# A change to a kernel

A Trainium2 kernel in raw Bass. Each change is traced through the code before it is run; then its result is given, and at the end why.

## The inputs

From the reference program:

~~~python
D_MODEL = 1024
BATCH = 1
SEQ = 512
DEPTH = 1
GRID_W = 64
CTX_LEN = 256
RET_HEADS = 8
RET_QK_DIM = 64
RET_V_DIM = 128
RET_QK_WIDTH = RET_HEADS * RET_QK_DIM
RET_V_WIDTH = RET_HEADS * RET_V_DIM
CHUNK = 128
ROPE_BASE = 10000.0
FOURIER_GROUPS = 4
FOURIER_GROUP_DIM = 128
FOURIER_WIDTH = FOURIER_GROUPS * FOURIER_GROUP_DIM
Q_OFF = 0
K_OFF = Q_OFF + RET_QK_WIDTH
V_OFF = K_OFF + RET_QK_WIDTH
G_OFF = V_OFF + RET_V_WIDTH
F_OFF = G_OFF + RET_V_WIDTH
IN_COLS = F_OFF + FOURIER_WIDTH
N_BRANCHES = 2
FFN_DIM = 2816
CONV_W = 3
N_MOD = 6
EPS = 1e-6
A_GROUPS = 8
A_WIDTH = 1024
A_GROUP_DIM = A_WIDTH // A_GROUPS
N_HEADS = 16
N_KV_HEADS = 4
HEAD_DIM = 64
B_WIDTH = N_HEADS * HEAD_DIM
KV_WIDTH = N_KV_HEADS * HEAD_DIM
WINDOW = 128
BLOCK = 128
N_EXPERTS = 16
CAPACITY_FACTOR = 2
D_EXPERT = 2048
OFF_U = 0
OFF_VA = OFF_U + A_WIDTH
OFF_Q = OFF_VA + A_WIDTH
OFF_K = OFF_Q + B_WIDTH
OFF_VB = OFF_K + KV_WIDTH
OFF_GATE = OFF_VB + KV_WIDTH
_drawn_inputs = setup_inputs
def setup_inputs(seed=0):
    out = dict(first_inputs(seed))
    for name, value in second_inputs(seed + 1).items():
        if name != "x":
            out[name + "_2"] = value
    return out
def setup_inputs(seed=0):
    import zlib
    import numpy as np
    out = dict(_drawn_inputs(seed))
    spreads = {}
    factors = {'b_mod': 4.787,
     'norm1_w': 4.223,
     'b_branch_gate': 8.0,
     'norm2_w': 3.28,
     'conv_b': 8.0,
     'ctx_2': 8.0,
     'c_ctx_2': 6.144,
     'b_ada_2': 5.752,
     'norm1_g_2': 8.0,
     'b_merge_gate_2': 8.0,
     'gmlp_ln_g_2': 8.0,
     'gmlp_ln_b_2': 8.0,
     'b_spatial_2': 8.0,
     'attn_sink_2': 8.0,
     'w_proj_b_2': 3.289,
     'norm2_g_2': 8.0}
    for name, (base, spread) in spreads.items():
        noise = np.random.default_rng([zlib.crc32(name.encode()), seed]).standard_normal(out[name].shape)
        drawn = base * np.exp(spread * noise) if base else spread * noise
        out[name] = __import__('jax').numpy.asarray(drawn.astype(out[name].dtype))
    for name, factor in factors.items():
        out[name] = (out[name] * factor).astype(out[name].dtype)
    return out
~~~

## The kernel

This version passes the check below. Parts that the changes do not touch are left out, as marked.

~~~python
from contextlib import ExitStack
import numpy as np
import concourse.bass as bass
from concourse import mybir
F32 = mybir.dt.float32
F32R = mybir.dt.float32r
ALU = mybir.AluOpType
ACT = mybir.ActivationFunctionType
AX = mybir.AxisListType
P = 128
D = 1024
KT = D // P
# ... lines 13 to 16 left out
SLOTS = 6
RAW = 3
# ... lines 19 to 23 left out
FFN = 2816
FT = FFN // P
UPN = FFN // 256
# ... lines 27 to 55 left out
PE_MODS = 4
FA_PARTS = ((2, 256, 256), (3, 512, 256), (0, 0, 128), (1, 128, 128))
def turns_before(i, by):
    return sum(min(window(j)[4], ACT_TURNS) if by == "A" else max(window(j)[4] - ACT_TURNS, 0)
               for j in range(i))
class Banks:
    def __init__(self):
        self.tiles, self.where, self.units = [], {}, []
    def add(self, name, by, width=1):
# ... lines 65 to 68 left out
        nth = sum(1 for t in self.tiles if t[1] == by) + 1
# ... lines 70 to 84 left out
def plan_banks():
# ... lines 86 to 92 left out
    def mod_step(tag, c):
        if c:
            b.add((tag, "T", c - 1), "D")
        if c < PE_MODS:
# ... lines 97 to 157 left out
    mod_step("mod2", 0)
    for j in range(UPN):
        for n in range(4):
            b.add(("up", j, n), "D")
        if j:
            mod_step("mod2", j)
    b.add(("mod2", "T", 10), "D")
# ... lines 165 to 169 left out
    b.add(("mod2", "T", 11), "D")
# ... lines 171 to 214 left out
def build_two_blocks(nc, x, c, ctx, c_ctx, w_mod, b_mod, norm1_w, w_in, ret_decay_f, ret_decay_b,
# ... lines 216 to 223 left out
    with es:
# ... lines 225 to 230 left out
        slots, slots_r = zip(*(two_types(f"weights{i}", SLOT) for i in range(SLOTS)))
# ... lines 232 to 236 left out
        cols = sb("cols", 4, P)
        mod_cols, mod_cols2 = sb("mod_cols", 48, 2), sb("mod_cols2", 48, 2)
        scale_a = sb("scale_a", 3, KT)
        sc_pad = sb("sc_pad", KT, 32)
        small = sb("small", 160)
        ps = es.enter_context(nc.psum_tensor("ps", [P, 8 * 512], F32))
        def const(name):
            a, b = CONST[name]
            return cst[:, a:b]
        ident = const("ident")
        eps_col = small[:, 0:1]
        def at(off, *dims, rounded=False):
            n = int(np.prod(dims))
            assert off + n <= AW, (off, n)
            v = (arena_r if rounded else arena)[:, off:off + n]
            if len(dims) == 2:
                v = v.rearrange("p (a b) -> p a b", a=dims[0])
            if len(dims) == 3:
                v = v.rearrange("p (a b c) -> p a b c", a=dims[0], b=dims[1])
            if len(dims) == 4:
                v = v.rearrange("p (a b c d) -> p a b c d", a=dims[0], b=dims[1], c=dims[2])
            return v
        def slot(i, k):
            return slots[i % SLOTS][:, :].rearrange("p (k n) -> p k n", k=k)
        names = """landed0 landed1 landed2 landed3 landed4 landed5 landed6 landed7 chunk_free tile_full freed_a freed_d consts_in
            vecs_in conv_in bcast_in dve_chain pool_chain ones_ready silu_ready mods_ready high_ready low_ready
            loads_turn merged_high merged_low branch_high branch_low act_high act_low h_plain
            h_rounded h4_ready sq_ready sum_ready quarter_high final_ready root_ready ctx_squared x_squared g_quarter recip_ready scaled h_ready rope_cos rope_in q_ready kw_ready
            decay_ready qdec_ready dist_in table_in table_arg table_exp table_ready o_square g_ready
            merged_ready conv_mid gelu_ready act_ready ln_ready ln_stats ln_root ya_ready exp_done
# ... lines 267 to 273 stand in the diff
            w = banks.tiles[banks.where[name]][4]
            k = banks.bank(name)
            return ps[:, k * 512:k * 512 + 512 * w]
        filled = []
        def claim(pe, name):
            for by, count in banks.before(name):
                pe.wait_ge(FREED[by], count)
            return tile(name)
        def fill(name, last):
            assert banks.where[name] == len(filled), name
            filled.append(name)
            last.then_inc(S["tile_full"], 1)
        def wait_full(eng, name):
            eng.wait_ge(S["tile_full"], banks.where[name] + 1)
            return tile(name)
        evacuated = {"A": 0, "D": 0}
        def free(name, by, last):
            _, b, _, nth, _ = banks.tiles[banks.where[name]]
            evacuated[by] += 1
            assert b == by and nth == evacuated[by], name
            if last is None:
                nc.vector.sem_inc(FREED[by], 1)
            else:
                last.then_inc(FREED[by], 1)
        def wait_freed(eng, name):
            _, by, _, nth, _ = banks.tiles[banks.where[name]]
            eng.wait_ge(FREED[by], nth)
        def kmaj(w, n0, n1):
            return w[:, n0:n1].rearrange("(k p) n -> p k n", p=P)
        chunks = []
        chunk_at = {}
        def chunk(name, *parts):
            chunk_at[name] = len(chunks)
            chunks.append(parts)
# ... lines 308 to 326 left out
            chunk(("m1", kind, part, nq), kmaj(w[0], o + 512 * nq, o + 512 * nq + 512))
            if kind == "gate":
                mod1(6 + i)
        def mod2(i):
            chunk(("mod2", i), kmaj(w_ada_2[0], 512 * i, 512 * i + 512))
        for nq in range(2):
            chunk(("out1", nq), kmaj(w_out[0], 512 * nq, 512 * nq + 512))
            mod1(10 + nq)
        for j in range(UPN):
            chunk(("up", j), kmaj(w_up[0], 256 * j, 256 * j + 256),
                  kmaj(w_up[0], FFN + 256 * j, FFN + 256 * j + 256))
            mod2(j)
        for j in range(6):
            part = w_down[0][512 * j:min(512 * j + 512, FFN), :].rearrange("(k p) n -> p k n", p=P)
            if j < 5:
                chunk(("down", j), part)
                if j == 0:
                    mod2(11)
            else:
                chunk(("down", j), part, ctx_2[0].rearrange("(t p) d -> p t d", p=P))
        for i in range(7):
            chunk(("in2", i), kmaj(w_in_2[0], 512 * i, 512 * i + 512))
        for kind, part, nq in MERGE:
            w, o = {("gate", "a"): (w_in_2, 3584), ("gate", "b"): (w_in_2, 3584 + D),
                    ("proj", "a"): (w_proj_a_2, 0), ("proj", "b"): (w_proj_b_2, 0)}[kind, part]
            chunk(("m2", kind, part, nq), kmaj(w[0], o + 512 * nq, o + 512 * nq + 512))
        for nq in range(2):
            chunk(("out2", nq), kmaj(w_out_2[0], 512 * nq, 512 * nq + 512))
        NCH = len(chunks)
# ... lines 356 to 367 stand in the diff
            name = order[split[i]]
            return SLOT // 2 if name == ("down", 5) or name[:3] == ("m1", "proj", "a") else SLOT
        gate_split = split.index(chunk_at["m2", "gate", "a", 0])
        def high_slot(i):
            return HIGH + i % 2
        def next_splits(issued, name):
            n = chunk_at[name]
            ahead = [i for i, m in enumerate(split) if m > n][:1]
            upto = ahead[0] + 1 if ahead and split[ahead[0]] <= n + 2 else len([m for m in split if m <= n])
            todo = range(issued[0], upto)
            issued[0] = max(issued[0], upto)
            return todo
        last_tile = {("down", 5): ("cT2", 3),
                     ("in1", 0): ("qk1", 3), ("in1", 1): ("qk1", 7), ("in1", 2): ("v", 0, 3),
                     ("in1", 3): ("v", 1, 3), ("in1", 4): ("g", 3), ("in1", 5): ("g", 7), ("in1", 6): ("f", 3),
                     ("in2", 0): ("u", 3), ("in2", 1): ("u", 7), ("in2", 2): ("va", 0, 3),
                     ("in2", 3): ("va", 1, 3), ("in2", 4): ("q2", 3), ("in2", 5): ("q2", 7),
                     ("in2", 6): ("vc2", 1)}
        for i in range(12):
            last_tile["mod1", i], last_tile["mod2", i] = ("mod1", i), ("mod2", i)
        for nq in range(2):
            for tag in ("m1", "m2"):
                for part in "ab":
                    for kind in ("gate", "proj"):
                        last_tile[tag, kind, part, nq] = (tag, kind, part, nq, 3)
            last_tile["out1", nq], last_tile["out2", nq] = ("out1", 4 * nq + 3), ("out2", 4 * nq + 3)
        for j in range(UPN):
# ... lines 395 to 402 stand in the diff
            elif order[n] in last_tile:
                sp.wait_ge(S["tile_full"], banks.where[last_tile[order[n]]] + 1)
            else:
                sp.wait_ge(S["chunk_free"], order[n][1] + 1)
        LOOP_FREE = 5
        LAST_BANK = 0 if banks.bank("nf2") >= 4 else 4
        merge_views = {"m1": (at(5120, KT, L), at(13312, KT, L)),
                       "m2": (at(8192, KT, L), at(12288, KT, L))}
        branches = {"m1": ((11264, FG), (0, KT)), "m2": ((0, KT), (4096, KT))}
        branch_views = {t: [at(o, k, L) for o, k in v] for t, v in branches.items()}
        branch_lows = {t: [at(o, k, L, rounded=True) for o, k in v] for t, v in branches.items()}
        norm_tags = ["n1", "nc", "n2", "n3", "nf1", "nc2", "n4", "nf2"]
        sq8 = at(0, KT, L)
        merged_low = {"m1": at(5120, KT, L, rounded=True), "m2": at(8192, KT, L, rounded=True)}
        SUMMED = {2: 0, 3: 1, 4: 2, 6: 3}
        NTH_SQUARES = {2: 0, 3: 1, 4: 2, 6: 3, 7: 4}
        TOKEN_ROOTS = {"n1": 1, "nc": 2, "nc2": 3}
        ctx_sums = small[:, 56:58]
        unused = at(0, TT, D)
        def squares(m, k):
            return at(4096 + 512 * k, L) if norm_tags[m] == "nf1" else sq8[:, k, :]
        final_w = cols[:, 0, V1["final"]:V1["final"] + KT]
        final_root, eps_squared = small[:, 48:56], small[:, 6:7]
        first_in2 = split.index(chunk_at["in2", 0])
        QUARTERS = {("up", 1): 0, ("in2", 0): 2, ("in2", 1): 6}
        root, recip = small[:, 40:44], small[:, 44:48]
        rows_v = at(5120, 4, P)
        m_sbs = [at(5632, 2, L), at(4096, 2, L), at(16384, 2, L)]
        def m_sb(tag, c):
            return m_sbs[2 if tag == "mod2" else 1 if c >= 4 else 0][:, c % 2, :]
        h_high = slots_r[SLOTS - 1][:, :].rearrange("p (k n) -> p k n", k=KT)
# ... lines 434 to 459 left out
        g_split = split.index(chunk_at["in1", 4])
# ... lines 461 to 474 left out
        hc2_slot = high_slot(split.index(chunk_at["in2", 5]))
# ... lines 476 to 512 left out
        chosen = hT[:, 2, :]
        aff = at(17408, TT, NE)
        rt_small = at(17472, 64)
        slot_of = at(17536, TT, NE)
        top8 = at(17600, 8)
        route_bias = rt_small[:, 16:32]
        perm_cols = rt_small[:, 32:48].rearrange("p (v r j) -> p v r j", v=2, r=2)
        slot_w = rt_small[:, 48:50]
        hmid = hT[:, 0:4, :].rearrange("p a b -> p (a b)")
        hmid_t = hT[:, 4:8, :].rearrange("p a b -> p (a b)").rearrange("p (k n) -> p k n", k=16)
        out_sb = at(0, TT, D)
        decay = small[:, 8:24]
        sink = small[:, 24:40]
        ea = small[:, 64:80]
        lg = small[:, 80:96]
        qcol = small[:, 96:108].rearrange("p (a b) -> p a b", a=3)
        ctxw = small[:, 112:144].rearrange("p (d t h) -> p d t h", d=2, t=CT)
        nsink = small[:, 64:80]
        neg_m, den, sink_e, rden, sink_t = (small[:, 80 + 8 * j:88 + 8 * j].rearrange("p (b r) -> p b r", b=2)
                                            for j in range(5))
        tops = small[:, 120:124].rearrange("p (b g) -> p b g", b=2)
        negmean = at(17536, 8)
        block = es.enter_context(nc.Block())
        @block.sync
        def _(sp):
            sp.dma_start(cst[:, :], consts).then_inc(S["consts_in"], 16)
            def early_load(name):
                i, src = early[name]
                k, w = src.shape[1], src.shape[2]
# ... lines 542 to 548 stand in the diff
                sl = n % RAW
                src = chunks[n]
                if len(src) == 1 or src[0].shape[2] == D:
                    o = 0
                    for part in src:
                        k, w = part.shape[1], part.shape[2]
                        sp.dma_start(slots[sl][:, o:o + k * w].rearrange("p (k n) -> p k n", k=k),
                                     part).then_inc(S[f"landed{sl}"], 16)
                        o += k * w
                else:
                    v = slot(sl, 8)
                    sp.dma_start(v[:, :, 0:256], src[0]).then_inc(S[f"landed{sl}"], 16)
                    sp.dma_start(v[:, :, 256:512], src[1]).then_inc(S[f"landed{sl}"], 16)
                if order[n] == ("in1", 0):
                    early_load(("mod1", 2))
                if order[n] == ("mod1", 3):
                    early_load("ctx")
                    for k, v in enumerate((ret_decay_f[0], ret_decay_b[0])):
                        sp.dma_start(small[:, 8 + 8 * k:16 + 8 * k], v.partition_broadcast(P)).then_inc(S["bcast_in"], 16)
                    sp.dma_start(small[:, 24:40], attn_sink_2[0].partition_broadcast(P)).then_inc(S["bcast_in"], 16)
            def load(it, m):
                e, step = 2 * it + m % 2, m // 2 % STEPS
                if m < 4 * STEPS:
                    w = (w_exp_gate_2, w_exp_up_2)[m // (2 * STEPS)]
                    src = w[0, e, 256 * step:256 * step + 256, :].rearrange("(p r) n -> p (r n)", r=2)
                else:
                    src = w_exp_down_2[0, e, 512 * step:512 * step + 512, :].rearrange("(p r) n -> p (r n)", r=4)
                sp.dma_start(eslots[m % ESLOTS][:, :], src).then_inc(S[f"landed{m % ESLOTS}"], 16)
            sp.wait_ge(S["tile_full"], banks.where["m2", "proj", "b", 1, 3] + 1)
            load(0, SLOTS)
            for n in range(NCH - RAW, NCH):
                wait_spent(sp, n)
                load(0, n % RAW)
            for i in sorted(range(len(split) - 2, len(split)), key=high_slot):
                wait_spent(sp, split[i])
                load(0, high_slot(i))
            load(0, SLOTS - 1)
            load(0, SLOTS + 1)
# ... lines 587 to 590 left out
            for t in range(TT):
                for hh in range(2):
                    wait_freed(sp, ("ot", t, hh))
                sp.dma_start(out[0, t * P:(t + 1) * P, :], out_sb[:, t, :]).then_inc(S["stored"], 16)
            sp.wait_ge(S["stored"], 16 * TT)
        @block.tensor
        def _(pe):
            def parts_of(cname, kt=KT):
                if chunk_at[cname] in split:
                    i = split.index(chunk_at[cname])
                    pe.wait_ge(S["low_ready"], i + 1)
                    sl = chunk_at[cname] % RAW, high_slot(i)
                    low, high = (slots_r[q][:, 0:split_words(i)].rearrange("p (k n) -> p k n", k=kt) for q in sl)
# ... lines 604 to 666 left out
            def mod_turn(tag, c):
                if c >= PE_MODS:
                    pe.wait_ge(S["mod_summed"], summed_mods(tag, c))
# ... lines 670 to 681 left out
            def mod_step(tag, c):
                if c:
                    mod_turn(tag, c - 1)
                if c >= PE_MODS:
                    return
                w = slot(landed(pe, (tag, c)), KT)
# ... lines 688 to 760 left out
            w = slot(landed(pe, "x"), TT)
# ... lines 762 to 770 left out
            w = slot(landed(pe, "ctx"), TT)
# ... lines 772 to 845 left out
            for g in range(FG):
                for m in range(2):
                    t = claim(pe, ("fa", g, m))
                    for k, c0, n in FA_PARTS:
                        pe.wait_ge(S["f_ready"], 1 if k >= 2 else 2)
# ... lines 851 to 864 left out
            mod_step("mod2", 0)
            for j in range(UPN):
                if j == 0:
                    first_tiles(("up", 0), [("up", 0, n) for n in range(4)], h_parts, "h_ready", 2 * KT)
                else:
                    feature_tiles(("up", j), [("up", j, n) for n in range(4)], h_parts)
                if j:
                    mod_step("mod2", j)
            mod_turn("mod2", 10)
# ... lines 874 to 888 left out
            def context():
                w = slot(chunk_at["down", 5] % RAW, 4)
# ... lines 891 to 896 left out
            mod_turn("mod2", 11)
# ... lines 898 to 905 left out
            pe.wait_ge(S["stage2_in"], 16 * 4)
# ... lines 907 to 1017 left out
                    att_values(i - 2)
            pe.wait_ge(S["pv_free"], UNITS)
            merge("m2")
            out_proj("out2", "m2", 6, "n4")
            for k in range(6, KT):
                route_step(k)
                norm_step(6, "n4", L, k)
            def turn_tokens(t, hh):
                turn(("ht", t, hh), [(k * P, xT[:, 4 * hh + k, t * P:(t + 1) * P]) for k in range(4)])
            for t, hh in ((0, 0), (0, 1)):
                turn_tokens(t, hh)
            pe.wait_ge(S["aff_ready"], 1)
            a = claim(pe, "affT")
            for t in range(TT):
                last = pe.transpose(a[0:NE, t * P:(t + 1) * P], aff[:, t, :], ident)
            fill("affT", last)
            for t in range(1, TT):
                for hh in range(2):
                    turn_tokens(t, hh)
            pe.wait_ge(S["mods_ready"], 3)
            v = claim(pe, "perm")[:, 0:16].rearrange("p (v r j) -> p v r j", v=2, r=2)
            for r in range(2):
                for g in range(2):
                    for i, src in enumerate((scale_a[:, 2, g:KT:2], mod_cols2[:, 24 + g:24 + KT:2, 0])):
                        last = pe.matmul(v[64 * g:64 * g + 64, i, r, :], ident[:, r:P:2], src, start=True, stop=True)
            fill("perm", last)
            pe.wait_ge(S["rank_ready"], 1)
            a = claim(pe, "slotT")
            for t in range(TT):
                last = pe.transpose(a[:, t * NE:(t + 1) * NE], rank[0:NE, t * P:(t + 1) * P], ident[0:NE, 0:NE])
# ... lines 1048 to 1054 stand in the diff
            def bank(b, n=1):
                return ps[:, b * 512:(b + n) * 512]
            def gather(it, steps=range(STEPS)):
                pe.wait_ge(S["sel_ready"], it + 1)
                for j in steps:
                    for r in range(2):
                        d = 2 * j + r
                        for t in range(TT):
                            last = pe.matmul(bank(6, 2)[:, d * P:(d + 1) * P],
                                             h2_tok[:, t, 256 * j + r:256 * j + 256:2],
                                             sels[it % 2][:, t, :], start=(t == 0), stop=(t == TT - 1))
                        if d % 4 == 3:
                            last.then_inc(S["xe_full"], 1)
            def widen(it, j, first, full):
                if first == 0 and j == 0:
                    pe.wait_ge(S["xe_low"], it + 1)
                if first == 0 and j == 2:
                    pe.wait_ge(S["xe_high"], it + 1)
                wa, wb = expert_chunk(it, first + 2 * j, 2), expert_chunk(it, first + 2 * j + 1, 2)
                b0 = 0 if first == 0 else 4
                for r in range(2):
                    start, stop = j + r == 0, j == STEPS - 1 and r == 1
                    for n in range(FQ):
                        la = pe.matmul(bank(b0 + n)[0:64, :], xe[:, 2 * j + r, 0:64],
                                       wa[:, r, n * 512:(n + 1) * 512], start=start, stop=stop)
                        lb = pe.matmul(bank(b0 + n)[64:128, :], xe[:, 2 * j + r, 64:128],
                                       wb[:, r, n * 512:(n + 1) * 512], start=start, stop=stop)
                        if stop and n < FQ - 1:
                            lb.then_inc(full, 1)
# ... lines 1084 to 1152 left out
        def _(act_e):
# ... lines 1154 to 1192 left out
            def prepare(name):
                for i in next_splits(issued, name):
                    sl = landed(act_e, order[split[i]])
                    if i >= 2:
                        wait_spent(act_e, split[i - 2])
# ... lines 1198 to 1200 left out
                    A(slots_r[high_slot(i)][:, 0:n], slots[sl][:, 0:n], ACT.Copy).then_inc(S["high_ready"], 1)
            def mod_load(tag, c):
                n = chunk_at[tag, c]
                wait_spent(act_e, n - RAW)
                act_e.dma_start(slot(n % RAW, KT), chunks[n][0]).then_inc(S[f"landed{n % RAW}"], 16)
            def half_high(kind, i, q):
                at_split = split.index(chunk_at[kind, i])
                if q == 0:
                    landed(act_e, (kind, i))
                    wait_spent(act_e, split[at_split - 2])
                c = slice(q * SLOT // 2, (q + 1) * SLOT // 2)
                A(slots_r[high_slot(at_split)][:, c], slots[split[at_split] % RAW][:, c], ACT.Copy).then_inc(
# ... lines 1213 to 1234 left out
            def merge_gates(tag, vi):
                for i, (kind, part, nq) in enumerate(MERGE):
                    if tag == "m1" and i in (1, 2, 3, 7):
                        mod_load("mod1", 10 if i == 7 else 6 + i)
# ... lines 1239 to 1302 left out
            A(ea, decay, ACT.Exp).then_inc(S["decay_exp"], 1)
            act_e.wait_ge(S["decay_ready"], 1)
            for d in range(2):
                for t in range(CT):
                    c0 = CONST["age"][0] + 2 * d + t
                    A(ctxw[:, d, t, :], lg[:, 8 * d:8 * d + 8], ACT.Exp, scale=cst[:, c0:c0 + 1]).then_inc(
                        S["decay_exp"], 1)
# ... lines 1310 to 1332 left out
            def g_high(q):
                if q == 0:
                    landed(act_e, ("in1", 4))
                    wait_spent(act_e, split[g_split - 2])
# ... lines 1337 to 1340 left out
                A(slots_r[high_slot(g_split)][:, c], slots[split[g_split] % RAW][:, c], ACT.Copy).then_inc(
# ... lines 1342 to 1381 left out
            mod_load("mod1", 5)
            prepare(("in1", 6))
            for t in range(2):
                copy_out(("f", t), f_tok[:, t, :])
            mod_load("mod1", 6)
            for g in range(FG):
                for m in range(2):
                    if g == 0 and m == 0:
                        act_e.wait_ge(S["g_ready"], 8)
                    copy_out(("fa", g, m), fa[:, g, m, :])
            merge_gates("m1", 0)
            prepare(("out1", 0))
            def between_out1(k):
                if k == 0:
                    mod_load("mod1", 11)
                if k == 3:
                    prepare(("out1", 1))
                if k == 6:
                    act_e.wait_ge(S["mod_summed"], summed_mods("mod1", 11))
                    mod_silu(3)
                    A(small[:, 1:2], eps_col, ACT.Sqrt)
                    mod_load("mod2", 0)
            norm_squares(2, "n2", xT, L, lambda k: wait_freed(act_e, ("out1", k)), after=between_out1)
            act_e.wait_ge(S["mods_ready"], 2)
            norm_affine(2, hT, L, lambda k: scale_a[:, 2, k:k + 1], lambda k: mod_cols[:, 24 + k, 0:1],
                        h_parts[0], 2)
            half_high("up", 1, 0)
            half_high("up", 1, 1)
            issued[0] += 1
            mod_rows("mod2", 0)
            def round_act(k):
# ... lines 1413 to 1420 stand in the diff
                    if j:
                        act_e.wait_ge(S["act_ready"], 2 * (j - 1) + 1 + n % 2)
                    A(conv[:, n, :], t, ACT.Identity, bias=cols[:, 2, 44 + f:45 + f],
                      scale=cols[:, 1, 44 + f:45 + f]).then_inc(S["conv_mid"], 1)
                    if n == 0:
                        prepare(("up", j))
                for n in range(2):
                    wait_freed(act_e, ("up", j, n))
                    A(gelu_a[:, n, :], conv[:, n, :], ACT.Gelu_apprx_tanh).then_inc(S["gelu_ready"], 1)
                if 0 < j < PE_MODS:
                    mod_rows("mod2", j)
# ... lines 1432 to 1438 stand in the diff
                if j < 5:
                    prepare(("down", j))
            def first_high(q):
                if q == 0:
                    landed(act_e, ("in2", 0))
                    wait_spent(act_e, split[first_in2 - 2])
                c = slice(q * SLOT // 4, (q + 1) * SLOT // 4)
                A(slots_r[high_slot(first_in2)][:, c], slots[split[first_in2] % RAW][:, c], ACT.Copy).then_inc(
                    S["quarter_high"], 1)
                if q == 3:
                    act_e.wait_ge(S["quarter_high"], QUARTERS["in2", 0] + 4)
                    act_e.sem_inc(S["high_ready"], 1)
            issued[0] = first_in2 + 1
            c_tok2 = slots[landed(act_e, ("down", 5))][:, 2 * D:4 * D].rearrange("p (t d) -> p t d", t=CT)
            act_e.wait_ge(S["chunk_free"], 1)
            token_squares(c_tok2, ctx_sums, range(CT)).then_inc(S["ctx_squared"], 1)
            act_e.wait_ge(S["mods_ready"], 3)
            A(final_root, final_root, ACT.Sqrt, bias=eps_col).then_inc(S["final_ready"], 1)
            first_high(0)
            first_high(1)
            act_e.wait_ge(S["final_ready"], 1)
            square_tiles(3, xT, L, lambda k: wait_freed(act_e, ("down", k)),
                         scale=lambda k: final_root[:, k:k + 1], after=lambda k: first_high(k + 2) if k < 2 else None)
            for k in range(0, KT // 2, 2):
                copy_out(("cT2", k), hc2[:, 2 * k:2 * k + 2, :].rearrange("p a b -> p (a b)"))
            norm_root(3, "n3", L, bias=eps_squared)
            norm_affine(3, hT, L, lambda k: scale_a[:, 0, k:k + 1], lambda k: mod_cols2[:, k, 0:1],
                        h_parts[0], 3)
            half_high("in2", 1, 0)
# ... lines 1468 to 1506 left out
            def att_exp(i, p):
                kv, n, _, _, nb = window(i)
                act_e.wait_ge(S["nm_ready"], 2 * i + p + 1)
                for g in range(2):
# ... lines 1511 to 1513 left out
                    if j >= 6:
# ... lines 1515 to 1517 left out
                        act_e.wait_ge(S["at_full"], sum(window(x)[4] for x in range(before)) + upto)
# ... lines 1519 to 1526 left out
            def att_keep(i, u):
                act_e.wait_ge(S["at_full"], sum(window(x)[4] for x in range(i)) + u + 1)
                A(prob_ts[i % 2][:, 512 * u:512 * u + 512], ps[:, (6 + u % 2) * 512:(7 + u % 2) * 512],
                  ACT.Copy).then_inc(S["at_kept_a"], 1)
            def gate_high(q):
                if q == 0:
                    landed(act_e, order[split[gate_split]])
                    wait_spent(act_e, split[gate_split - 2])
                    wait_full(act_e, ("vc2", CT - 1))
                c = slice(q * SLOT // 4, (q + 1) * SLOT // 4)
                last = A(slots_r[high_slot(gate_split)][:, c], slots[split[gate_split] % RAW][:, c], ACT.Copy)
# ... lines 1538 to 1600 left out
        def _(ve):
# ... lines 1602 to 1609 left out
            def prepare(name):
                for i in next_splits(issued, name):
                    sl, n = split[i] % RAW, split_words(i)
                    ve.wait_ge(S["high_ready"], i + 1)
                    ve.tensor_tensor(slots_r[sl][:, 0:n], slots[sl][:, 0:n],
                                     slots_r[high_slot(i)][:, 0:n].bitcast(F32), ALU.subtract).then_inc(
                        S["low_ready"], 1)
            def half_low(kind, i, q):
                at_split = split.index(chunk_at[kind, i])
                ve.wait_ge(S["quarter_high"], QUARTERS[kind, i] + q + 1)
                c = slice(q * SLOT // 2, (q + 1) * SLOT // 2)
                sl = split[at_split] % RAW
                last = ve.tensor_tensor(slots_r[sl][:, c], slots[sl][:, c],
# ... lines 1623 to 1630 left out
            def mod_sum(tag, c):
                w = slot(landed(ve, (tag, c)), KT)
                acc = m_sb(tag, c)
                for k in range(KT):
                    if k == 0:
                        ve.wait_ge(S["silu_ready"], 2 if tag == "mod1" else 4)
                        if c >= 2 and (tag, c) not in (("mod1", 4), ("mod1", 5)):
                            wait_full(ve, (tag, "T", c - 2))
                        last = ve.tensor_scalar(acc, w[:, 0, :], sc_pad[:, 0, 0:1], None, ALU.mult)
                    else:
                        last = ve.scalar_tensor_tensor(acc, w[:, k, :], sc_pad[:, k, 0:1], acc, ALU.mult, ALU.add)
                    if k < KT - 1:
                        link(last)
                    else:
                        last.then_inc(S["mod_summed"], 1)
            def mod_columns(tag, c):
# ... lines 1647 to 1649 left out
                if c >= PE_MODS:
# ... lines 1651 to 1655 left out
            def mod_scales(tag, which):
                cc, vi = (mod_cols, 0) if tag == "mod1" else (mod_cols2, 3)
                for i in which:
# ... lines 1659 to 1662 left out
                    if tag == "mod2" and i == 0:
# ... lines 1664 to 1727 left out
            def merged_tiles(tag):
                for i, (kind, part, nq) in enumerate(MERGE):
                    p = "ab".index(part)
                    prepare((tag, kind, part, nq))
                    if tag == "m1" and i < 4:
                        mod_sum("mod1", 6 + i)
# ... lines 1734 to 1751 left out
                if tag == "m1":
                    mod_sum("mod1", 10)
# ... lines 1754 to 1758 left out
            def projected(tag, cc):
# ... lines 1760 to 1766 left out
                if tag == "out1":
                    mod_columns("mod1", 10)
                    residual([(tag, 4)], 16, cc, 4)
                    mod_sum("mod1", 11)
# ... lines 1771 to 1806 left out
            ve.wait_ge(S["decay_exp"], 1)
# ... lines 1808 to 1819 left out
            ve.wait_ge(S["decay_exp"], 5)
# ... lines 1821 to 1838 left out
                        free("S", "D", ve.tensor_copy(state[:, :, :, :].rearrange("p d j e -> p (d j e)"), ss))
# ... lines 1840 to 1857 left out
            sl = split[g_split] % RAW
            for q in range(4):
                ve.wait_ge(S["g_quarter"], q + 1)
                c = slice(q * SLOT // 4, (q + 1) * SLOT // 4)
                last = ve.tensor_tensor(slots_r[sl][:, c], slots[sl][:, c],
                                        slots_r[high_slot(g_split)][:, c].bitcast(F32), ALU.subtract)
            ve.wait_ge(S["high_ready"], g_split + 1)
            last.then_inc(S["low_ready"], 1)
            issued[0] = g_split + 1
            for j in range(H1 // 2 - 2, H1 // 2):
                for g in range(2):
                    finish_head(j, g)
            ve.wait_ge(S["o_square"], H1)
            for n in range(KT):
                if n % 4 == 0:
                    prepare(("in1", 4 + n // 4))
                wait_freed(ve, ("g", n))
                ve.tensor_tensor(obuf[:, n, :], at(10240 + 512 * n, L), obuf[:, n, :], ALU.mult).then_inc(
                    S["g_ready"], 1)
                if n == 4:
                    mod_sum("mod1", 4)
            for t in range(2):
                wait_freed(ve, ("f", t))
                b = wait_full(ve, ("f", t + 2))
                last = ve.tensor_tensor(f_tok[:, 2 + t, :], f_tok[:, t, :], b, ALU.subtract)
                if t:
                    last.then_inc(S["f_ready"], 1)
                free(("f", t + 2), "D", ve.tensor_tensor(f_sums[:, t, :], f_tok[:, t, :], b, ALU.add))
            wait_freed(ve, ("f", TT - 1))
# ... lines 1887 to 1894 stand in the diff
                t = wait_full(ve, ("z", g))
                ve.tensor_copy(z[:, g, :].rearrange("p (r four) -> p four r", four=4)[:, 0:4:2, :],
                               t[:, 0:256].rearrange("p (j r) -> p j r", j=2))
                free(("z", g), "D", ve.tensor_copy(z[:, g, 1:L:2], t[:, 256:512]))
            merged_tiles("m1")
            projected("out1", mod_cols)
            norm_recip(2, "n2", L)
            norm_scale(2, "n2", xT, hT, L, split_h=(2, *h_parts))
            half_low("up", 1, 0)
            half_low("up", 1, 1)
            issued[0] += 1
            def act_rest(k0):
                for k in range(k0, min(k0 + 4, FT)):
                    ve.wait_ge(S["act_high"], k + 1)
                    ve.tensor_tensor(act_low_v[:, k, :], act[:, k, :], act_high(k).bitcast(F32),
                                     ALU.subtract).then_inc(S["act_low"], 1)
            for j in range(UPN):
                for n in range(4):
                    f = 2 * j + n % 2 + (FT if n >= 2 else 0)
                    ve.wait_ge(S["conv_mid"], 4 * j + n + 1)
                    t = wait_full(ve, ("up", j, n))
                    link(ve.scalar_tensor_tensor(conv[:, n, 1:L], t[:, 0:L - 1], cols[:, 1, f:f + 1],
                                                 conv[:, n, 1:L], ALU.mult, ALU.add))
                    free(("up", j, n), "D", ve.scalar_tensor_tensor(
# ... lines 1919 to 1926 stand in the diff
                wait_freed(ve, ("up", j, 3))
                for n in range(2):
                    ve.wait_ge(S["gelu_ready"], 2 * j + n + 1)
                    ve.tensor_tensor(act[:, 2 * j + n, :], gelu_a[:, n, :], conv[:, 2 + n, :],
                                     ALU.mult).then_inc(S["act_ready"], 1)
                if j:
                    mod_columns("mod2", j - 1)
            mod_columns("mod2", 10)
            mod_scales("mod2", (0, 1, 2))
            for j in range(6):
                act_rest(4 * j + 4)
                if j < 5:
                    prepare(("down", j))
                if j == 0:
                    mod_sum("mod2", 11)
            issued[0] = first_in2 + 1
            for n in range(KT):
                residual([("down", n)], 40, mod_cols, n)
                if n < 4:
                    ve.wait_ge(S["quarter_high"], QUARTERS["in2", 0] + n + 1)
                    c = slice(n * SLOT // 4, (n + 1) * SLOT // 4)
                    sl = split[first_in2] % RAW
                    last = ve.tensor_tensor(slots_r[sl][:, c], slots[sl][:, c],
                                            slots_r[high_slot(first_in2)][:, c].bitcast(F32), ALU.subtract)
                    if n == 3:
                        ve.wait_ge(S["high_ready"], first_in2 + 1)
                        last.then_inc(S["low_ready"], 1)
            issued[0] = first_in2 + 2
            def context():
# ... lines 1956 to 1961 left out
            mod_columns("mod2", 11)
# ... lines 1963 to 1973 left out
            ve.wait_ge(S["stage2_in"], 16 * 4)
# ... lines 1975 to 2039 left out
            def att_keep(i, u):
                if u >= window(i)[4]:
                    return
                ve.wait_ge(S["at_full"], sum(window(x)[4] for x in range(i)) + u + 1)
# ... lines 2044 to 2052 left out
            def gate_low(q):
                sl = split[gate_split] % RAW
                ve.wait_ge(S["high_ready"], gate_split + 1)
                c = slice(q * SLOT // 4, (q + 1) * SLOT // 4)
                last = ve.tensor_tensor(slots_r[sl][:, c], slots[sl][:, c],
# ... lines 2058 to 2175 left out
        def _(po):
# ... lines 2177 to 2216 left out
            def decay_queries(j):
                for d in range(2):
                    po.wait_ge(S["table_in"], 2 * j + d + 1)
                    po.tensor_tensor(qdec[:, d, :], qdec[:, d, :], obuf[:, 2 + 2 * j, :], ALU.mult).then_inc(
                        S["qdec_ready"], 1)
            for j in range(H1 // 2):
                for h in range(2 * j, 2 * j + 2):
                    table_argument(h)
                for h in range(2 * j, 2 * j + 2):
                    table_diagonal(h)
                if j != 1:
                    decay_queries(max(j - 1, 0))
            decay_queries(H1 // 2 - 1)
            po.wait_ge(S["g_ready"], KT)
            po.dma_start(dft_cols[:, :, :], dft_len).then_inc(S["dist_in"], 16)
            po.dma_start(dftd[:, :, :], dft_dim).then_inc(S["dist_in"], 16)
            def sum_squares(m):
                for k in range(1, KT - 1):
                    po.wait_ge(S["sq_ready"], KT * NTH_SQUARES[m] + k + 1)
                    if k > 1:
                        po.wait_ge(S["sum_ready"], (KT - 2) * SUMMED[m] + k - 1)
                    po.tensor_tensor(squares(m, k), squares(m, k), squares(m, k - 1),
                                     ALU.add).then_inc(S["sum_ready"], 1)
            def add_parts(tag):
                a, b = merge_views[tag]
                for nq in range(2):
                    for n in range(4):
                        wait_freed(po, (tag, "proj", "b", nq, n))
                        k = 4 * nq + n
# ... lines 2246 to 2251 stand in the diff
            sum_squares(3)
            wait_full(po, ("down", KT - 1))
            po.dma_start(ln_rows[:, 0, :], gmlp_ln_g_2[0].partition_broadcast(P)).then_inc(S["stage2_in"], 16)
            po.dma_start(ln_rows[:, 1, :], gmlp_ln_b_2[0].partition_broadcast(P)).then_inc(S["stage2_in"], 16)
            po.dma_start(bs_rows[:, :, :], b_spatial_2[0].partition_broadcast(P)).then_inc(S["stage2_in"], 16)
            po.dma_start(ws_raw[:, :, :], w_spatial_2[0].rearrange("g p q -> p g q")).then_inc(
                S["stage2_in"], 16)
            sum_squares(4)
            for g in range(NG):
                wait_freed(po, ("mix", g))
                wait_freed(po, ("u", g))
                po.tensor_tensor(ug[:, g, :], ug[:, g, :], mixed[:, g % 2, :], ALU.mult).then_inc(
                    S["ya_ready"], 1)
            wait_full(po, ("mix", NG - 1))
            po.dma_start(rope_cs2[:, :, :], rope2).then_inc(S["rope_in"], 16)
            po.wait_ge(S["rope_in"], 32)
            po.wait_ge(S["ya_ready"], NG)
            for i in range(8):
                rope_cosines("q2", i, 8 + i, rope_cs2, raw2, rcos2)
            for i in range(2):
                rope_cosines("k2", i, 16 + i, rope_cs2, raw2, rcos2)
            add_parts("m2")
            sum_squares(6)
def rope_table(angles, signs):
    return np.stack([np.cos(angles), signs[:, None] * np.sin(angles)], 1)
def shape_constants():
    f = np.float32
    c = np.zeros((P, NCONST), f)
    def put(name, v):
# ... lines 2281 to 2344 left out
~~~

## The check

Each version is built for the chip and then run in the instruction-level simulator with its race detector on. The run must end, and the outputs must be finite and agree with the reference within bounds. A version can fail by a data race, a semaphore race, a deadlock, NaN or inf, wrong values, a read of memory that it has not written, or a refusal by the build. The simulator fills memory that was never written with NaN and refuses most reads of bytes that still belong to an earlier tile.

## Change 1, to the kernel above

~~~diff
--- before.py
+++ after.py
@@ -267,7 +267,7 @@
             kdup_ready mask_ready as_half as_full nm_ready sink_arg sink_exp at_full at_kept_a at_kept_d
             r_ready pv_full pv_free row_ready aff_exp router_in router_w aff_ready rank_ready sel_ready wsel_full
             wsel_ready xe_full xe_low xe_high gate_full up_full silu_done hm_ready hmt_full hmt_ready y_ready sc_full x_added
-            f_ready stored decay_exp stage2_in mod_summed""".split()
+            f_ready stored decay_exp stage2_in mod_summed mod_landed""".split()
         S = {n: es.enter_context(nc.semaphore(n)) for n in names}
         FREED = {"A": S["freed_a"], "D": S["freed_d"]}
         def tile(name):
@@ -356,12 +356,21 @@
         order = {n: name for name, n in chunk_at.items()}
         split = [n for n, name in enumerate(chunk_at)
                  if name[0] in ("in1", "in2", "m1", "m2", "up", "down", "out1", "out2")]
+        def on_gpsimd_queue(name):
+            return name[0] == "mod2" and name[1] >= 1
+        def on_scalar_queue(name):
+            return name[0] == "mod1" and name[1] >= 5 or name == ("mod2", 0)
+        def queued_parts(n):
+            return 0 if on_gpsimd_queue(order[n]) else len(chunks[n])
         def landed(eng, name):
             if name in early:
                 eng.wait_ge(S[f"landed{early[name][0]}"], 16)
                 return early[name][0]
             n = chunk_at[name]
-            loads = sum(len(chunks[m]) for m in range(n % RAW, n + 1, RAW))
+            if on_gpsimd_queue(name):
+                eng.wait_ge(S["mod_landed"], 16 * name[1])
+                return n % RAW
+            loads = sum(queued_parts(m) for m in range(n % RAW, n + 1, RAW))
             eng.wait_ge(S[f"landed{n % RAW}"], 16 * loads)
             return n % RAW
         def split_words(i):
@@ -395,8 +404,6 @@
             last_tile["up", j] = ("up", j, 3)
         def summed_mods(tag, c):
             return c - PE_MODS + 1 + (12 - PE_MODS if tag == "mod2" else 0)
-        def on_scalar_queue(name):
-            return name[0] == "mod1" and name[1] >= 5 or name[0] == "mod2"
         def wait_spent(sp, n):
             if order[n][0] in ("mod1", "mod2") and order[n][1] >= PE_MODS:
                 sp.wait_ge(S["mod_summed"], summed_mods(*order[n]))
@@ -542,7 +549,7 @@
                 sp.dma_start(slots[i][:, 0:k * w].rearrange("p (k n) -> p k n", k=k), src).then_inc(S[f"landed{i}"], 16)
             early_load("x")
             for n in range(NCH):
-                if on_scalar_queue(order[n]):
+                if on_scalar_queue(order[n]) or on_gpsimd_queue(order[n]):
                     continue
                 if n >= RAW:
                     wait_spent(sp, n - RAW)
@@ -1048,7 +1055,7 @@
             fill("slotT", last)
             def expert_chunk(it, m, rows):
                 sl = m % ESLOTS
-                loads = sum(len(chunks[n]) for n in range(sl, NCH, RAW)) if sl < RAW else int(sl < SLOTS)
+                loads = sum(queued_parts(n) for n in range(sl, NCH, RAW)) if sl < RAW else int(sl < SLOTS)
                 pe.wait_ge(S[f"landed{m % ESLOTS}"],
                            16 * (loads + it * (PAIR_CHUNKS // ESLOTS) + m // ESLOTS + 1))
                 return eslots[m % ESLOTS][:, :].rearrange("p (r n) -> p r n", r=rows)
@@ -1413,8 +1420,6 @@
                 act_e.wait_ge(S["act_ready"], k + 1 if k < FT - 2 else FT)
                 A(act_high(k), act[:, k, :], ACT.Copy).then_inc(S["act_high"], 1)
             for j in range(UPN):
-                if j:
-                    mod_load("mod2", j)
                 for n in range(4):
                     f = 2 * j + n % 2 + (FT if n >= 2 else 0)
                     t = wait_full(act_e, ("up", j, n))
@@ -1432,7 +1437,7 @@
                 if j == UPN - 2:
                     for k in range(4):
                         round_act(k)
-            mod_load("mod2", 11)
+            wait_full(act_e, ("up", UPN - 1, 3))
             for j in range(6):
                 for k in range(4 * j + 4, min(4 * j + 8, FT)):
                     round_act(k)
@@ -1887,8 +1892,8 @@
             ve.tensor_tensor(f_tok[:, 0, :], f_sums[:, 0, :], f_sums[:, 1, :], ALU.add)
             ve.tensor_tensor(f_tok[:, 1, :], f_sums[:, 0, :], f_sums[:, 1, :], ALU.subtract).then_inc(
                 S["f_ready"], 1)
+            mod_sum("mod1", 5)
             prepare(("in1", 6))
-            mod_sum("mod1", 5)
             mod_columns("mod1", 4)
             mod_columns("mod1", 5)
             for g in range(FG):
@@ -1919,8 +1924,10 @@
                         conv[:, n, 0:L - 1], t[:, 1:L], cols[:, 2, f:f + 1], conv[:, n, 0:L - 1],
                         ALU.mult, ALU.add))
                     if n == 0:
+                        if j > PE_MODS:
+                            mod_sum("mod2", j)
                         prepare(("up", j))
-                        if j >= PE_MODS:
+                        if j == PE_MODS:
                             mod_sum("mod2", j)
                     if (j, n) == (UPN - 1, 1):
                         act_rest(0)
@@ -2246,6 +2253,10 @@
                         po.tensor_tensor(a[:, k, :], a[:, k, :], b[:, k, :], ALU.add).then_inc(S["merged_ready"], 1)
             add_parts("m1")
             sum_squares(2)
+            for c in range(1, 12):
+                n = chunk_at["mod2", c]
+                wait_spent(po, n - RAW)
+                po.dma_start(slot(n % RAW, KT), chunks[n][0]).then_inc(S["mod_landed"], 16)
             po.wait_ge(S["mod_summed"], summed_mods("mod2", 11))
             po.dma_start(sc_pad[:, :, 0:NE], w_router_2[0].rearrange("(k p) e -> p k e", p=P)).then_inc(
                 S["router_in"], 16)
~~~

### Trace

1. The hunks, in order.
 - Names: adds the semaphore `mod_landed`.
 - Helpers: `on_gpsimd_queue` takes `("mod2", c)` for c from 1 to 11. `on_scalar_queue` moves and keeps only `("mod2", 0)` of mod2. `queued_parts` leaves Pool loads out of the `landed{sl}` counts. `landed` waits `16 * name[1]` on `mod_landed` for Pool chunks.
 - The old `on_scalar_queue` is removed.
 - Sync loop: skips Pool chunks as well.
 - `expert_chunk`: counts with `queued_parts`.
 - Scalar: drops `mod_load("mod2", j)` for j = 1..10. `mod_load("mod2", 11)` becomes `wait_full(act_e, ("up", 10, 3))`.
 - Vector: `mod_sum("mod1", 5)` goes before `prepare(("in1", 6))`. For j > 4, `mod_sum("mod2", j)` goes before `prepare(("up", j))`.
 - Pool: a loop loads mod2 1..11 into `slot(n % RAW, KT)`, each adding 16 to `mod_landed`.

2. Chunk order: `chunk(("up", j), ...)` is followed by `mod2(j)`, and `mod2(11)` follows `("down", 0)`. With N for mod2 c, N-1 is up c, N-2 is mod2 c-1 and N-3 is up c-1. For c = 11, N-1 is down 0, N-2 is mod2 10 and N-3 is up 10, so the pattern holds. The Pool wait for mod2 c is therefore on up c-1. The first branch of `wait_spent` covers mods of index 4 and above; the `elif order[n] in last_tile` branch covers `("up", c-1)`, whose entry is `("up", c-1, 3)`. The wait is `tile_full` past that tile.

3. Is a slot overwritten too early? mod2 c takes the slot of up c-1, whose last reader is the PE work that fills `("up", c-1, 3)`; the fill's increment hangs on `last`. The next user of the slot is N+3, up c+2 for the middle trips, and the sync queue waits `wait_spent(sp, N)`: `mod_summed` for c >= 4, tile_full of `("mod2", c)` below that. The slot contents are ordered.

4. Do the `landed` counts still agree? Sync and Scalar loads still add 16 per part to `landed{sl}`. Pool loads add nothing there, and `queued_parts` gives 0 for them. `expert_chunk` uses the same sum. `split`, `wait_spent` and the slot numbers do not depend on it. mod2 0 stays on Scalar and is counted. The targets match the increments.

5. Did Scalar lose a wait? `mod_load("mod2", j)` waited for up j-1; the body of trip j begins with `wait_full(act_e, ("up", j, n))`, which comes later on `tile_full`. The load of mod2 11 waited for up 10 (step 2), and the new `wait_full` waits for the same tile. Closed.

6. Can the Pool loop hang? It starts after `sum_squares(2)`, whose squares come from Scalar's `norm_squares(2, ...)` before the up phase. mod2 1 waits for up 0, which needs no Pool load. PE, in trip j, runs up j and then `mod_step("mod2", j)`. For j < 4 that waits for mod2 j, issued after up j-1. For j >= 4 it turns mod2 j-1, summed by Vector in trip j-1. Vector's new order in trip j > 4: `mod_sum("mod2", j)` needs mod2 j (after up j-1) and `wait_full` of T j-2, which PE turns after up j-1. Neither needs up j+1, which `prepare(("up", j))` produces through `next_splits`. No cycle here.

7. `mod_sum("mod1", 5)` before `prepare(("in1", 6))`: Scalar runs `mod_load("mod1", 5)` before its own `prepare(("in1", 6))`, so the load is not behind the work Vector delays. `("mod1", 5)` is exempt from the `wait_full` on T 3. Where mod1 5 sits among the chunks is left out. Nothing printed forms a cycle.

8. `mod_landed` itself. Pool issues mod2 c once tile `("up", c-1, 3)` is full. Consumers wait 16*c: PE for c = 1..3 through `mod_step`, Vector for c >= 4 through `mod_sum`. Question: when mod2 c+1 is issued, has mod2 c landed?
 - c = 1: mod2 1 is issued after up 0. PE runs up 1, then `mod_step("mod2", 1)`. The tile `("up", 1, 3)` is filled before that step waits for mod2 1. Pool needs only that tile to issue mod2 2. So mod2 1 and mod2 2 can be in flight together while PE waits for 16.
 - c = 6: mod2 7 waits for up 6. up 6 needs its low half from `prepare(("up", 5))`, which follows `mod_sum("mod2", 5)`. That waits for mod2 5, not mod2 6. The load of up 6 waits for mod2 4. Vector's wait for 96 is in trip 6, after the n = 0 tile; the printed Vector code frees `("up", 6, 0)` before that wait.
 - c = 10: mod2 11 waits for up 10, while Vector waits for 160 in trip 10. Same shape.

9. Could a bank claim hold `("up", c, 3)` until the mod2 c wait? For c < 4 the wait on mod2 c is on PE itself, after the four up tiles in program order, so no claim inside up c can depend on it. For c = 1..3 the overlap thus needs no assumption about left-out bank lines. Could Pool be held otherwise? Its loop contains only `wait_spent(po, n - RAW)` and the `dma_start`; there is no wait on `mod_landed`.

10. Is queue order enough? The Trainium skill's DMA page says a DMA's increment of 16 is one +1 from each of up to 16 engines that finish independently, and that when two DMAs in flight share one semaphore a wait for an earlier total can be met by early completions of the later one. It asks for one semaphore per in-flight slot. With mod2 1 at, say, 12 engines done and mod2 2 at 4, `mod_landed` reads 16 and PE would read a slot whose load has not ended. The waits at 16, 32, 48 can be met by different increments. Nor does any wait of a consumer order the issue of mod2 c+1 behind the wait for mod2 c.

11. The old arrangement differed: each slot had its own `landed{sl}`, and the next load of that slot waited for the previous contents to be spent, so the loads of two chunks on one count were never open across a wait. Of the other shared DMA semaphores printed, `stage2_in` is waited on at its full total, `16 * 4`.

12. Operands: a Pool DMA from DRAM to an F32 slot is a plain copy and legal. The router load still follows `mod_summed` of mod2 11, so `sc_pad` is safe.

13. Weighing: slot reuse, counts, lost Scalar waits and cycles all closed on printed lines. The fault is the single `mod_landed`, first met at PE's wait for mod2 1 (value 16) with up to two loads open, mod2 2 possibly issued. A data race on the slot is the consequence, but the wait is the cause, and a detector of semaphore ordering meets it first. The remaining doubt is whether the simulator takes one queue's DMAs as completing in order. Forecast: a semaphore race.

Verdict before the run: it fails with a semaphore race (chance of passing: 20 in 100).

### Result

The version failed with a semaphore race.

~~~text
SemaphoreRace: Pool (I-14718) increments semaphore 205:mod_landed from 16 to 32 and is not ordered after PE (I-3121)'s wait for it >= 16, which can be met by Pool (I-14716) (incremented it to 16) and also by this update: on hardware the wait may pass after either.
~~~

## Trying a fix

Steps 8 and 10 found it. I-14716 is the load of mod2 1 and I-14718 that of mod2 2. PE (I-3121) waits for 16 on `mod_landed`, and the raise from 16 to 32 is ordered after no such wait. Each raw slot needs its own Pool count.

~~~diff
--- before.py
+++ after.py
@@ -268,5 +268,5 @@
             r_ready pv_full pv_free row_ready aff_exp router_in router_w aff_ready rank_ready sel_ready wsel_full
             wsel_ready xe_full xe_low xe_high gate_full up_full silu_done hm_ready hmt_full hmt_ready y_ready sc_full x_added
-            f_ready stored decay_exp stage2_in mod_summed mod_landed""".split()
+            f_ready stored decay_exp stage2_in mod_summed mod_landed0 mod_landed1 mod_landed2""".split()
         S = {n: es.enter_context(nc.semaphore(n)) for n in names}
         FREED = {"A": S["freed_a"], "D": S["freed_d"]}
@@ -369,5 +369,6 @@
             n = chunk_at[name]
             if on_gpsimd_queue(name):
-                eng.wait_ge(S["mod_landed"], 16 * name[1])
+                loads = sum(on_gpsimd_queue(order[m]) for m in range(n % RAW, n + 1, RAW))
+                eng.wait_ge(S[f"mod_landed{n % RAW}"], 16 * loads)
                 return n % RAW
             loads = sum(queued_parts(m) for m in range(n % RAW, n + 1, RAW))
@@ -2257,5 +2258,5 @@
                 n = chunk_at["mod2", c]
                 wait_spent(po, n - RAW)
-                po.dma_start(slot(n % RAW, KT), chunks[n][0]).then_inc(S["mod_landed"], 16)
+                po.dma_start(slot(n % RAW, KT), chunks[n][0]).then_inc(S[f"mod_landed{n % RAW}"], 16)
             po.wait_ge(S["mod_summed"], summed_mods("mod2", 11))
             po.dma_start(sc_pad[:, :, 0:NE], w_router_2[0].rearrange("(k p) e -> p k e", p=P)).then_inc(
~~~

Mod2 chunks lie two apart, so mod2 c and c+3 share a slot and a count. Load c+3 waits for up c+2. For c up to 3, PE has passed its wait by then; above that, up c+2 needs `prepare(("up", c + 1))`, which follows `mod_sum("mod2", c)` on Vector. Thus no count has two loads open across a wait. Two more semaphores must fit beside number 205, under 256. A fault hidden in left-out lines is the remaining risk. Chance of passing: 86 in 100.

The patched version passed the check.

The run confirms that a Pool count per slot is enough for the checker; the patched version was not run on a chip. It cures the fault and takes no overlap away: Pool may still issue mod2 c+1 before the wait for mod2 c. The reordered `mod_sum` calls were not tested alone. `dist_in` also takes two Pool loads in a row, but their waits are left out, so nothing there is shown to need mending.

## Why change 1 failed

The deciding rule is in the Trainium skill's DMA page: with two DMAs in flight on one semaphore, early engine completions of the second can fill the first's count. Before the change these lines were protected by `landed{n % RAW}`, one count per slot, whose next load waited until the slot was spent. A chip could be harmed: that page records stale reads from this pattern in one test program (not run here).

The trace in hindsight. Step 8's c = 1 case, with step 10's rule, decided it.

Step 6 is false in "For j >= 4 it turns mod2 j-1, summed by Vector": at j = 4 it turns mod2 3, which is below `PE_MODS = 4`, so Vector never sums it; the words hold from j = 5.

Step 11 does not cover `dist_in` and `bcast_in`, whose waits are left out. Step 10's "any wait of a consumer" leans on left-out bank claims for c of 4 and above. Step 13's "up to two loads open" does not hold at c = 4, where Vector runs `prepare(("up", 4))` before `mod_sum("mod2", 4)`: mod2 4, 5 and 6 can be open together. Step 13's "all closed on printed lines" is too strong: step 7 had itself noted that the place of `("mod1", 5)` among the chunks is left out.

The result settles step 13's doubt for this wait: here the checker does not take the two Pool DMAs' increments of `mod_landed` as landing in order. The patched version bears out the safety that steps 3 to 7 argued for, as far as the check reaches, but not the false words of step 6.

To carry over. When several DMAs raise one completion semaphore, check for each wait on a partial total whether a later DMA on that semaphore is ordered after the wait, or after the completion of the DMAs that the wait counts. If it is ordered after neither, add such an order or give each in-flight slot its own semaphore.
